# Transformer layers with windowed attention, dense and expert feed-forward blocks

A Trainium2 kernel in raw Bass, and a series of changes to it. Each change is traced through the code, then its result is given.

Each engine runs its own instruction stream, and semaphores order the streams. Most float32 matmuls are made of three float32r products of high and low parts, issued by `product`, while the scalar engine makes the high parts and the vector engine the low parts. In attention, each pair of heads goes through `NT` = 8 query tiles: `attend_pe` writes scores to banks 0 to 3, transposes probabilities into banks 4 to 7 and forms the PV product in `Y_OUT`. `attend_dve` takes the biased maximum with `tensor_tensor_reduce` and normalises, and `attend_act` does the exponentials; both share the copies out of PSUM. The semaphores `sc`, `ttr`, `nmax`, `ex`, `pn`, `tr`, `pt_hi`, `pt_lo`, `pv`, `y_a` and `y_d` count these steps per tile, or per tile and head.

## The inputs

The reference program's inputs, by name, type and shape:

~~~text
x: float32 [1, 1024, 1024]
norm1_l0: float32 [1024]
w_in_l0: float32 [1024, 2304]
rel_bias_a_l0: float32 [8, 513]
sinks_b_l0: float32 [8]
w_out_l0: float32 [1024, 1024]
norm2_l0: float32 [1024]
ffn_gate_l0: float32 [1024, 2816]
ffn_up_l0: float32 [1024, 2816]
ffn_down_l0: float32 [2816, 1024]
norm1_l1: float32 [1024]
w_in_l1: float32 [1024, 2048]
v_norm_l1: float32 [1024]
w_spatial_l1: float32 [8, 128, 128]
b_spatial_l1: float32 [8, 128]
w_out_l1: float32 [1024, 1024]
norm2_l1: float32 [1024]
router_l1: float32 [1024, 8]
exp_gate_l1: float32 [8, 1024, 3584]
exp_up_l1: float32 [8, 1024, 3584]
exp_down_l1: float32 [8, 3584, 1024]
t5_bias: float32 [32, 8]
final_norm: float32 [1024]
~~~

## The kernel

This version passes the check below. Parts that the changes do not touch are left out, as marked.

~~~python
from contextlib import ExitStack
import numpy as np
import concourse.bass as bass
from concourse import mybir
F32 = mybir.dt.float32
F32R = mybir.dt.float32r
U32 = mybir.dt.uint32
I32 = mybir.dt.int32
ALU = mybir.AluOpType
ACT = mybir.ActivationFunctionType
AX = mybir.AxisListType
P = 128
D = 1024
T = 1024
KD = D // P
HALF = T // 2
NT = T // P
CHUNK = 64
HD = 64
NEG = -1e30
EPS = 1e-6
LEFT_A, LEFT_B = 8, 1
TILES_A = (LEFT_A + 2) * CHUNK // P
TILES_B = 2
REL_CLIP = 256
PAIRS_A = PAIRS_B = 4
F_DENSE = 2816
F_EXP = 3584
NE = 8
NG = 8
CAP = 384
WIDTHS = (240, 256, 272, 288, 304, 336, CAP)
PIECES = -(-T // CAP)
NCAND = PIECES * NE
SLOTS = 2 * T + CAP
def t5_onehot():
    width = P + TILES_B * P - 1
    rel = TILES_B * P - 1 - np.arange(width)
    n = np.abs(rel)
    large = 8 + (np.log(np.maximum(n, 1).astype(np.float32) / np.float32(8))
                 / np.float32(np.log(128 / 8)) * np.float32(8)).astype(np.int32)
    large = np.minimum(large, 15)
    bucket = np.where(rel < 0, 16, 0) + np.where(n < 8, n, large)
    return (bucket[None, :] == np.arange(32)[:, None]).astype(np.float32)
EXT_A = P + TILES_A * P - 1
EXT_B = P + TILES_B * P - 1
def build(nc, io):
    ctx = ExitStack()
    with ctx:
        def sem(name):
            return ctx.enter_context(nc.semaphore(name))
        def sb(name, shape, dt=F32, scope=ctx):
            return scope.enter_context(nc.sbuf_tensor(name, shape, dt))
# ... lines 54 to 64 left out
        ps = ctx.enter_context(nc.psum_tensor("ps", [P, 8 * 512], F32))
        def bank(b, n=512, off=0):
            return ps[:, 512 * b + off:512 * b + off + n]
# ... lines 68 to 161 left out
        h_d = nc.dram_tensor("h_d", [P, KD, T], F32)
        xrow_d = nc.dram_tensor("xrow_d", [T, D], F32)
        hrow_d = nc.dram_tensor("hrow_d", [T, D], F32)
        yrow_d = nc.dram_tensor("yrow_d", [SLOTS, D], F32)
        tok_d = nc.dram_tensor("tok_d", [SLOTS, 1], U32)
        extA_d = nc.dram_tensor("extA_d", [8, EXT_A], F32)
        extB_d = nc.dram_tensor("extB_d", [8, EXT_B], F32)
        tabA_d = nc.dram_tensor("tabA_d", [8, P, TILES_A * P], F32)
        tabB_d = nc.dram_tensor("tabB_d", [8, P, TILES_B * P], F32)
# ... lines 171 to 182 left out
        sc, ttr, nmax, ex, es, st2, pn = (sem(n) for n in ("sc", "ttr", "nmax", "ex", "es", "st2", "pn"))
        tr, pt_hi, pt_lo, pv, y_a, y_d = (sem(n) for n in ("tr", "pt_hi", "pt_lo", "pv", "y_a", "y_d"))
        sp_hi, sp_lo, h_in, op_mm, op_add = (sem(n) for n in ("sp_hi", "sp_lo", "h_in", "op_mm", "op_add"))
        r_in, r_hi, r_lo, lg_mm, lg_cp, r_own, rk_mm = (sem(n) for n in ("r_in", "r_hi", "r_lo", "lg_mm", "lg_cp", "r_own", "rk_mm"))
# ... lines 187 to 192 left out
        f_got, f_out = ([sem(f"{n}{b}") for b in range(2)] for n in ("f_got", "f_out"))
        silu_done, mul_done, act_hi, act_lo, y_add = (sem(n) for n in ("silu_done", "mul_done", "act_hi", "act_lo", "y_add"))
        ws_in, ws_masked, ws_hi, ws_lo, g_in, h_st = (sem(n) for n in ("ws_in", "ws_masked", "ws_hi", "ws_lo", "g_in", "h_st"))
        v_gelu, v_sq, v_stat, v_norm, v_hi, v_lo = (sem(n) for n in ("v_gelu", "v_sq", "v_stat", "v_norm", "v_hi", "v_lo"))
        u_gelu, sv_mm, z_add, v_root = (sem(n) for n in ("u_gelu", "sv_mm", "z_add", "v_root")); tabw = sem("tabw")
        def load_units(sp, src, q, c):
            for j in (2 * c, 2 * c + 1):
                if not (isinstance(q, int) and q == 0):
                    sp.wait_ge(lo_done, 4 * q + j - 3)
                sp.dma_start(wraw[:, j], src[:, j - 2 * c]).then_inc(raw[j], 16)
        def hi_part(act, q, j):
            act.wait_ge(raw[j], 16 * q + 16)
            if not (isinstance(q, int) and q == 0):
                act.wait_ge(unit_used, 4 * q + j - 3)
            act.activation(wh[:, j], wraw[:, j], ACT.Copy).then_inc(hi_done, 1)
        def lo_part(dve, q, j):
            dve.wait_ge(hi_done, 4 * q + j + 1)
            dve.tensor_tensor(wl[:, j], wraw[:, j], wh[:, j].bitcast(F32),
                              ALU.subtract).then_inc(lo_done, 1)
        def product(pe, out, a_hi, a_lo, b_hi, b_lo, first, last):
            pe.matmul(out, a_hi, b_hi, start=first, stop=False)
            pe.matmul(out, a_hi, b_lo, start=False, stop=False)
            return pe.matmul(out, a_lo, b_hi, start=False, stop=last)
        def wtile(w, j, k):
            return w[:, j, k * P:(k + 1) * P]
        def norm_act(act, n, src, half, dst, whole=None):
            cols = slice(half * HALF, half * HALF + HALF)
            for k in range(KD):
                if 8 * n + k - 1 > 0:
                    act.wait_ge(n_squ, 8 * n + k - 1)
                act.activation(sq[:, k % 2], src[:, k, cols], ACT.Square).then_inc(n_sq, 1)
            act.wait_ge(n_squ, 8 * n + 8)
            act.activation(rs[:], bank(7), ACT.Sqrt, bias=epsc[:, 0:1], scale=1.0 / D).then_inc(n_rs, 1)
            for k in range(KD):
                act.wait_ge(n_t, 8 * n + k + 1)
                act.activation(dst(0, k), whole[:, k, cols] if whole else tb[:, k % 2], ACT.Copy).then_inc(n_hi, 1)
        def norm_dve(dve, n, src, half, g, dst, whole=None):
            cols = slice(half * HALF, half * HALF + HALF)
            dve.wait_ge(n_rs, n + 1)
            dve.reciprocal(rstd[:], rs[:]).then_inc(n_rstd, 1)
            dve.wait_ge(n_rstd, n + 1)
            def low(k):
                dve.wait_ge(n_hi, 8 * n + k + 1)
                dve.tensor_tensor(dst(1, k), whole[:, k, cols] if whole else tb[:, k % 2], dst(0, k).bitcast(F32), ALU.subtract).then_inc(n_lo, 1)
            for k in range(KD):
                if 8 * n + k - 1 > 0:
                    dve.wait_ge(n_lo, 8 * n + k - 1)
                dve.scalar_tensor_tensor(whole[:, k, cols] if whole else tb[:, k % 2], src[:, k, cols], gains[:, g, k:k + 1], rstd[:],
                                         ALU.mult, ALU.mult).then_inc(n_t, 1)
                if k >= 1:
                    low(k - 1)
            low(KD - 1)
        def norm_pe(pe, n):
            for k in range(KD):
                pe.wait_ge(n_sq, 8 * n + k + 1)
                pe.matmul(bank(7), ones[:], sq[:, k % 2], start=k == 0, stop=k == KD - 1).then_inc(n_squ, 1)
        def xdst(half):
            return lambda part, k: (xh, xl)[part][:, k, half * HALF:half * HALF + HALF]
        def proj_qk_pe(pe, q, j, b):
            pe.wait_ge(lo_done, 4 * q + j + 1)
            for half in range(2):
                c = slice(half * HALF, half * HALF + HALF)
                for k in range(KD):
                    mm = product(pe, bank(b + half), wtile(wh, j, k), wtile(wl, j, k), xh[:, k, c], xl[:, k, c],
                                 k == 0, k == KD - 1)
                mm.then_inc((bank_full, unit_used)[half], 1)
        def proj_v_pe(pe, q, j, b, units):
            pe.wait_ge(lo_done, 4 * q + j + units)
            for t in range(NT):
                o = bank(b + t // 4, P, P * (t % 4))
                c = slice(t * P, t * P + P)
                for k in range(KD):
                    mm = product(pe, o, xh[:, k, c], xl[:, k, c], wtile(wh, j, k), wtile(wl, j, k),
                                 k == 0, k == KD - 1)
                if t == 3:
                    mm.then_inc(bank_full, 1)
            mm.then_inc(unit_used, units)
        def evac_pairs(hi, lo, b):
            if len(hi.shape) == 3:
                return [(bank(b + g).rearrange("p (a c) -> p a c", c=P), hi[:, 4 * g:4 * g + 4], lo[:, 4 * g:4 * g + 4])
                        for g in range(2)]
            return [(bank(b + g), hi[:, g * HALF:g * HALF + HALF], lo[:, g * HALF:g * HALF + HALF]) for g in range(2)]
        def evac_act(act, m, used, hi, lo, b):
            for g, (src, h_, _) in enumerate(evac_pairs(hi, lo, b)):
                if g == 0:
                    act.wait_ge(bank_full, m + 1)
                else:
                    act.wait_ge(unit_used, used)
                act.activation(h_, src, ACT.Copy).then_inc(pj_hi, 1)
        def evac_dve(dve, e, hi, lo, b):
            for g, (src, h_, l_) in enumerate(evac_pairs(hi, lo, b)):
                dve.wait_ge(pj_hi, e + g + 1)
                dve.tensor_tensor(l_, src, h_.bitcast(F32), ALU.subtract).then_inc(pj_lo, 1)
        Y_OUT = bank(5, 256, 256)
        def tiles_of(t, n):
            return min(t + 1, n)
        def attend_pe(pe, p, e, n):
            def scores(t, h):
                nk = tiles_of(t, n)
                if t >= 1:
                    pe.wait_ge(ttr, 16 * p + 2 * t + h - 1)
                hp = slice(h * HD, h * HD + HD)
                tc = slice(t * P, t * P + P)
                k0 = (t + 1 - nk) * P
                for c0 in range(0, nk * P, 512):
                    w = min(512, nk * P - c0)
                    kc = slice(k0 + c0, k0 + c0 + w)
                    mm = product(pe, bank(2 * h, w, c0), qh[hp, tc], ql[hp, tc], kh[hp, kc], kl[hp, kc], True, True)
                mm.then_inc(sc, 1)
            pe.wait_ge(pj_lo, e)
            scores(0, 0)
            scores(0, 1)
            for t in range(NT):
                nk = tiles_of(t, n)
                if t + 1 < NT:
                    scores(t + 1, 0)
                    scores(t + 1, 1)
                if t >= 1:
                    pe.wait_ge(y_a, 8 * p + t)
                    pe.wait_ge(y_d, 8 * p + t)
                for h in range(2):
                    pe.wait_ge(pn, 16 * p + 2 * t + h + 1)
                    if t >= 1:
                        pe.wait_ge(pt_lo, 16 * p + 2 * t + h - 1)
                    for kk in range(nk):
                        mm = pe.transpose(bank(4 + 2 * h, P, P * kk), prob[:, t % 2, h, kk * P:kk * P + P], ident[:])
                    mm.then_inc(tr, 1)
                pe.wait_ge(pt_lo, 16 * p + 2 * t + 2)
                for kk in range(nk):
                    vt = t + 1 - nk + kk
                    mm = product(pe, Y_OUT, vh[:, vt], vl[:, vt], pth[:, :, kk * P:kk * P + P],
                                 ptl[:, :, kk * P:kk * P + P], kk == 0, kk == nk - 1)
                mm.then_inc(pv, 1)
            pe.wait_ge(ttr, 16 * p + 16)
            pe.wait_ge(pt_lo, 16 * p + 16)
            pe.wait_ge(y_a, 8 * p + 8)
            pe.wait_ge(y_d, 8 * p + 8)
        def attend_dve(dve, p, n, sink):
            def softmax_a(t, h):
                w = tiles_of(t, n) * P
                dve.wait_ge(sc, 16 * p + 2 * t + h + 1)
                if t == 0 and h == 0:
                    dve.wait_ge(bias_in, 16 * p + 16)
                    if sink:
                        dve.wait_ge(sink_cp, p - PAIRS_A + 1)
                if t >= 2:
                    dve.wait_ge(tr, 16 * p + 2 * t + h - 3)
                dve.sem_inc(past, 1)
                dve.tensor_tensor_reduce(prob[:, t % 2, h, 0:w], bank(2 * h, w), bias[:, h, (n * P - w):n * P],
                                         1.0 / 8, sinkp[:, h:h + 1] if sink else -3e38, ALU.add, ALU.max,
                                         stat[:, h, 0:1]).then_inc(ttr, 1)
                dve.wait_ge(ttr, 16 * p + 2 * t + h + 1)
                dve.tensor_scalar(stat[:, h, 1:2], stat[:, h, 0:1], -1.0, None, ALU.mult).then_inc(nmax, 1)
            def softmax_b(t, h):
                w = tiles_of(t, n) * P
                s = 16 * p + 2 * t + h
                dve.wait_ge(ex, s + 1)
                total = stat[:, h, 2:3]
                if sink:
                    dve.tensor_tensor(stat[:, h, 4:5], stat[:, h, 2:3], stat[:, h, 3:4], ALU.add).then_inc(es, 1)
                    dve.wait_ge(es, s - 16 * PAIRS_A + 1)
                    total = stat[:, h, 4:5]
                dve.reciprocal(stat[:, h, 5:6], total).then_inc(st2, 1)
                dve.wait_ge(st2, s + 1)
                dve.tensor_scalar(prob[:, t % 2, h, 0:w], prob[:, t % 2, h, 0:w], stat[:, h, 5:6], None,
                                  ALU.mult).then_inc(pn, 1)
            softmax_a(0, 0)
            softmax_a(0, 1)
            softmax_b(0, 0)
            softmax_b(0, 1)
            for t in range(NT):
                w = tiles_of(t, n) * P
                if t + 1 < NT:
                    softmax_a(t + 1, 0)
                    softmax_a(t + 1, 1)
                for h in range(2):
                    dve.wait_ge(pt_hi, 16 * p + 2 * t + h + 1)
                    dve.tensor_tensor(ptl[:, h, 0:w], bank(4 + 2 * h, w), pth[:, h, 0:w].bitcast(F32),
                                      ALU.subtract).then_inc(pt_lo, 1)
                if t + 1 < NT:
                    softmax_b(t + 1, 0)
                    softmax_b(t + 1, 1)
                dve.wait_ge(pv, 8 * p + t + 1)
                dve.tensor_copy(yT[HD:P, p, t * P:t * P + P], Y_OUT[HD:P, P:2 * P]).then_inc(y_d, 1)
        def attend_act(act, p, n, sink):
            if sink:
                act.activation(sinkp[:], sinks[:, bass.ds(2 * (p - PAIRS_A), 2)], ACT.Copy).then_inc(sink_cp, 1)
                act.wait_ge(sink_cp, p - PAIRS_A + 1)
            def exps(t, h):
                w = tiles_of(t, n) * P
                act.wait_ge(nmax, 16 * p + 2 * t + h + 1)
                if sink:
                    act.activation(stat[:, h, 3:4], sinkp[:, h:h + 1], ACT.Exp, bias=stat[:, h, 1:2])
                act.activation(prob[:, t % 2, h, 0:w], prob[:, t % 2, h, 0:w], ACT.Exp, bias=stat[:, h, 1:2],
                               accum_out=stat[:, h, 2:3]).then_inc(ex, 1)
            exps(0, 0)
            exps(0, 1)
            for t in range(NT):
                w = tiles_of(t, n) * P
                if t + 1 < NT:
                    exps(t + 1, 0)
                    exps(t + 1, 1)
                if t >= 1:
                    act.wait_ge(pv, 8 * p + t)
                for h in range(2):
                    act.wait_ge(tr, 16 * p + 2 * t + h + 1)
                    act.activation(pth[:, h, 0:w], bank(4 + 2 * h, w), ACT.Copy).then_inc(pt_hi, 1)
                act.wait_ge(pv, 8 * p + t + 1)
                act.activation(yT[0:HD, p, t * P:t * P + P], Y_OUT[0:HD, 0:P], ACT.Copy).then_inc(y_a, 1)
        def split_act(act, n):
            if n == 0:
                act.wait_ge(y_a, 64)
                act.wait_ge(y_d, 64)
            else:
                act.wait_ge(z_add, 32)
                act.wait_ge(unit_used, 4 * Q_OUT1)
            for k in range(KD):
                act.activation(xh[:, k], yT[:, k], ACT.Copy).then_inc(sp_hi, 1)
        def split_dve(dve, n):
            for k in range(KD):
                dve.wait_ge(sp_hi, 8 * n + k + 1)
                dve.tensor_tensor(xl[:, k], yT[:, k], xh[:, k].bitcast(F32), ALU.subtract).then_inc(sp_lo, 1)
        def out_proj_pe(pe, q0, n):
            with pe.Fori(0, 2) as i:
                for j in range(4):
                    proj_qk_pe(pe, i + q0, j, 2 * j)
                pe.wait_ge(op_add, 8 * i + (16 * n + 8))
        def out_proj_act(act, q0, n):
            with act.Fori(0, 2) as i:
                for j in range(4):
                    hi_part(act, i + (q0 + 1), j)
        def out_proj_dve(dve, q0, n):
            m0 = (M_OUT0, M_OUT1)[n]
            with dve.Fori(0, 2) as i:
                for j in range(4):
                    for half in range(2):
                        if half == 0:
                            dve.wait_ge(bank_full, 4 * i + (m0 + j + 1))
                        else:
                            dve.wait_ge(unit_used, 4 * i + (4 * q0 + j + 1))
                        o = hT[:, bass.ds(4 * i + j, 1), half * HALF:half * HALF + HALF].rearrange("p a t -> p (a t)")
                        dve.tensor_tensor(o, o, bank(2 * j + half), ALU.add).then_inc(op_add, 1)
                    lo_part(dve, i + (q0 + 1), j)
        def units(eng, q0, phi, n, body, first=0):
            full, rest = divmod(n, 4)
            if full:
                with eng.Fori(0, full) as i:
                    for r in range(4):
                        body(i + (q0 + (phi + r) // 4), (phi + r) % 4, 4 * i + (first + r))
            for r in range(4 * full, n):
                body(q0 + (phi + r) // 4, (phi + r) % 4, first + r)
        def gate_up_pe(pe, q0, phi, nf, n, xs, f0):
            def body(q, j, u):
                par, up = (j - phi) % 4 // 2, (j - phi) % 2
                pe.wait_ge(lo_done, 4 * q + j + 1)
                if up:
                    pe.wait_ge(mul_done, u + f0 + 1)
                else:
                    pe.wait_ge(silu_done, u + f0 + 1)
                for k in range(KD):
                    mm = product(pe, bank(2 * up + par, n), wtile(wh, j, k), wtile(wl, j, k),
                                 xs[0][:, k, 0:n], xs[1][:, k, 0:n], k == 0, k == KD - 1)
                mm.then_inc(unit_used, 1)
            tiles(pe, q0, phi, nf, body)
        def tiles(eng, q0, phi, nf, body):
            with eng.Fori(0, nf // 2) as i:
                for r in range(4):
                    body(i + (q0 + (phi + r) // 4), (phi + r) % 4, 2 * i + r // 2)
        def gate_up_act(act, q0, phi, nf, n, a_hi, f0, buf):
            def body(q, j, f):
                par, up = (j - phi) % 4 // 2, (j - phi) % 2
                if not up:
                    act.wait_ge(unit_used, 4 * q + j + 1)
                    act.wait_ge(act_lo, f + f0 + 1)
                    act.activation(buf[:, par, 0:n], bank(par, n), ACT.Silu).then_inc(silu_done, 1)
                hi_part(act, q + 1, j)
                if up:
                    act.wait_ge(mul_done, f + f0 + 3)
                    o = a_hi[:, bass.ds(f, 1), 0:n].rearrange("p a t -> p (a t)")
                    act.activation(o, buf[:, par, 0:n], ACT.Copy).then_inc(act_hi, 1)
            tiles(act, q0, phi, nf, body)
        def gate_up_dve(dve, q0, phi, nf, n, a_hi, a_lo, f0, buf):
            def body(q, j, f):
                par, up = (j - phi) % 4 // 2, (j - phi) % 2
                if up:
                    dve.wait_ge(silu_done, f + f0 + 3)
                    dve.wait_ge(unit_used, 4 * q + j + 1)
                    dve.tensor_tensor(buf[:, par, 0:n], buf[:, par, 0:n], bank(2 + par, n), ALU.mult).then_inc(mul_done, 1)
                lo_part(dve, q + 1, j)
                if up:
                    dve.wait_ge(act_hi, f + f0 + 1)
                    oh, ol = (a[:, bass.ds(f, 1), 0:n].rearrange("p a t -> p (a t)") for a in (a_hi, a_lo))
                    dve.tensor_tensor(ol, buf[:, par, 0:n], oh.bitcast(F32), ALU.subtract).then_inc(act_lo, 1)
            tiles(dve, q0, phi, nf, body)
        def down_pe(pe, q0, phi, nf, n, a_hi, a_lo, b):
            def body(q, j, u, first=False, last=False):
                pe.wait_ge(lo_done, 4 * q + j + 1)
                for ff in range(2):
                    rh, rl = (a[:, bass.ds(2 * u + ff, 1), 0:n].rearrange("p a t -> p (a t)") for a in (a_hi, a_lo))
                    for d in range(4):
                        c = slice(512 * ff + P * d, 512 * ff + P * d + P)
                        mm = product(pe, bank(b + d, n), wh[:, j, c], wl[:, j, c], rh, rl,
                                     first and ff == 0, last and ff == 1)
                mm.then_inc(unit_used, 1)
            nu = nf // 2
            body(q0, phi, 0, first=True)
            full = (nu - 2) // 4
            units(pe, q0 + (phi + 1) // 4, (phi + 1) % 4, 4 * full, body, first=1)
            for r in range(1 + 4 * full, nu):
                body(q0 + (phi + r) // 4, (phi + r) % 4, r, last=r == nu - 1)
        def feed_act(act, q0, phi, n):
            units(act, q0 + 1, phi, n, lambda q, j, u: hi_part(act, q, j))
        def feed_dve(dve, q0, phi, n):
            units(dve, q0 + 1, phi, n, lambda q, j, u: lo_part(dve, q, j))
        def at(u):
            return divmod(u, 4)
        NF_D = F_DENSE // P
        U_DENSE = 32
        PER_DENSE = 3 * NF_D
        Q_V = (U_DENSE + 2 * PER_DENSE) // 4
        Q_U, Q_OUT1, Q_MOE = Q_V + 2, Q_V + 4, Q_V + 6
        def dense_dst(part, k):
            return (xdh, xdl)[part][:, k]
        def dense_pe(pe):
            for half in range(2):
                u0 = U_DENSE + half * PER_DENSE
                norm_pe(pe, 2 + half)
                pe.wait_ge(n_lo, 8 * (3 + half))
                gate_up_pe(pe, *at(u0), NF_D, HALF, (xdh, xdl), half * NF_D)
                pe.wait_ge(act_lo, (half + 1) * NF_D + 2)
                down_pe(pe, *at(u0 + 2 * NF_D), NF_D, HALF, ah, al, 4)
                down_pe(pe, *at(u0 + 2 * NF_D + NF_D // 2), NF_D, HALF, ah, al, 0)
                pe.wait_ge(y_add, 8 * half + 8)
        def dense_act(act):
            for half in range(2):
                u0 = U_DENSE + half * PER_DENSE
                if half == 0:
                    act.wait_ge(op_add, 16)
                else:
                    act.wait_ge(y_add, 8)
                norm_act(act, 2 + half, hT, half, dense_dst)
                gate_up_act(act, *at(u0), NF_D, HALF, ah, half * NF_D, st)
                feed_act(act, *at(u0 + 2 * NF_D), NF_D)
        def dense_dve(dve):
            for half in range(2):
                u0 = U_DENSE + half * PER_DENSE
                norm_dve(dve, 2 + half, hT, half, 1, dense_dst)
                gate_up_dve(dve, *at(u0), NF_D, HALF, ah, al, half * NF_D, st)
                for part in range(2):
                    u1 = u0 + 2 * NF_D + part * (NF_D // 2)
                    feed_dve(dve, *at(u1), NF_D // 2)
                    dve.wait_ge(unit_used, u1 + NF_D // 2)
                    for d in range(4):
                        o = hT[:, 4 * part + d, half * HALF:half * HALF + HALF]
                        dve.tensor_tensor(o, o, bank((4, 0)[part] + d), ALU.add).then_inc(y_add, 1)
        def mix_pe(pe):
            norm_pe(pe, 4)
            norm_pe(pe, 5)
            pe.wait_ge(n_lo, 48)
            for half in range(2):
                if half == 1:
                    pe.wait_ge(v_gelu, NT)
                for j in range(4):
                    pe.wait_ge(lo_done, 4 * (Q_V + half) + j + 1)
                    for kk in range(2):
                        k = 2 * j + kk
                        for t in range(NT):
                            c = slice(t * P, t * P + P)
                            mm = product(pe, bank(t), xh[:, k, c], xl[:, k, c], wh[:, j, 512 * kk:512 * kk + 512],
                                         wl[:, j, 512 * kk:512 * kk + 512], k == 0, k == KD - 1)
                    mm.then_inc(unit_used, 1)
            pe.wait_ge(v_gelu, 2 * NT)
            pe.wait_ge(ws_lo, 1)
            with pe.Fori(0, 2) as i:
                for j in range(4):
# ... lines 568 to 573 left out
                    for t in range(NT):
                        mm = product(pe, bank(b + 2 + t // 4, P, P * (t % 4)), vgh[:, t], vgl[:, t], wgh, wgl, True, True)
                    mm.then_inc(sv_mm, 1)
                pe.wait_ge(z_add, 16 * i + 16)
            pe.wait_ge(sp_lo, 2 * KD)
            out_proj_pe(pe, Q_OUT1, 1)
        def mix_act(act):
# ... lines 581 to 593 left out
            act.wait_ge(v_stat, 1)
            act.activation(vstat[:, 3], vstat[:, 2], ACT.Sqrt, bias=epsc[:, 0:1], scale=1.0 / D).then_inc(v_root, 1)
            act.wait_ge(v_norm, NT)
            with act.Fori(0, 2) as i:
# ... lines 598 to 657 left out
        R_GATE, R_SENT = 6, 7 + NT
        def route_pe(pe):
# ... lines 660 to 663 left out
            for t in range(NT):
                c = slice(t * P, t * P + P)
                for k in range(KD):
                    e = slice(k * NE, k * NE + NE)
                    mm = product(pe, bank(6, NE, t * NE), xh[:, k, c], xl[:, k, c], rwh[:, e], rwl[:, e], k == 0, k == KD - 1)
            mm.then_inc(lg_mm, 1)
            for b in range(32):
                if b >= 4:
                    pe.wait_ge(row_cp, b - 3)
                src = (yT, hT)[b // 16]
                for i in range(4):
                    mm = pe.transpose(bank(b % 4, P, P * i), src[:, 4 * (b % 2) + i, b % 16 // 2 * P:b % 16 // 2 * P + P], ident[:])
                mm.then_inc(tr_mm, 1)
                if b == 8:
                    pe.wait_ge(r_own, R_SENT)
                    pe.matmul(bank(5, NT * NE), below[:], sent[:].rearrange("p t e -> p (t e)"), start=True, stop=False)
                    pe.matmul(bank(5, NT * NE), ones[:], before[:, 0:NT].rearrange("p t e -> p (t e)"), start=False, stop=True)
                    pe.matmul(bank(4, NE), ones[:], before[:, NT], start=True, stop=True).then_inc(rk_mm, 1)
        def route_act(act):
            act.wait_ge(op_add, 32)
# ... lines 684 to 705 left out
            def own(ins):
                n[0] += 1
                ins.then_inc(r_own, 1)
                dve.wait_ge(r_own, n[0])
# ... lines 710 to 764 left out
        def route_pool(pool):
# ... lines 766 to 773 left out
            pool.iota(iota8[:], [[0, NT], [1, NE]], base=0, channel_multiplier=0,
                      allow_small_or_imprecise_dtypes=True).then_inc(r_cst, 1)
            pool.iota(tokid[:], [[P, NT]], base=0, channel_multiplier=1).then_inc(r_cst, 1)
            pool.iota(icnt[:], [[1, NCAND + 1]], base=1, channel_multiplier=0,
                      allow_small_or_imprecise_dtypes=True).then_inc(r_cst, 1)
            pool.memset(gt[:], 0.0).then_inc(r_cst, 1)
            pool.dma_start(rw[:], io["router"]).then_inc(r_in, 16)
# ... lines 781 to 783 left out
            for t in range(NT):
                for c in range(2):
                    pool.indirect_dma_start(tok_d[:], bass.IndirectOffsetOnAxis(ap=slot[:, c, t:t + 1], axis=0),
                                            tokid[:, t:t + 1], None).then_inc(tok_st, 16)
            pool.wait_ge(tok_st, 16 * 2 * NT)
            for b in range(4):
                pool.wait_ge(row_st[b], 16 * 8)
        def fetch_rows(pool, it, base):
            pool.dma_start(tokl[:], tok_d[bass.ds(base, CAP)].rearrange("(s p) a -> p (s a)", p=P),
                           allow_slow_non_contiguous=True).then_inc(list_in, 16)
            pool.wait_ge(list_in, 16 * it + 16)
            pool.sem_inc(past, 1)
            for s_ in range(CAP // P):
                pool.indirect_dma_start(xg[:, s_], None, xrow_d[:],
                                        bass.IndirectOffsetOnAxis(ap=tokl[:, s_:s_ + 1], axis=0)).then_inc(x_got, 16)
        def turn_x_pe(pe, it):
            pe.wait_ge(x_got, 48 * it + 48)
            for k in range(KD):
                if k >= 4:
                    pe.wait_ge(x_lo, 8 * it + (k - 3))
                for s_ in range(CAP // P):
                    mm = pe.transpose(bank(k % 4, P, P * s_), xg[:, s_, k * P:k * P + P], ident[:])
                mm.then_inc(xt_mm, 1)
        def turn_x_act(act, it):
            for k in range(KD):
                act.wait_ge(xt_mm, 8 * it + (k + 1))
                act.activation(exh[:, k], bank(k % 4, CAP), ACT.Copy).then_inc(x_hi, 1)
        def turn_x_dve(dve, it):
            for k in range(KD):
                dve.wait_ge(x_hi, 8 * it + (k + 1))
                dve.tensor_tensor(exl[:, k], bank(k % 4, CAP), exh[:, k].bitcast(F32), ALU.subtract).then_inc(x_lo, 1)
        NF_E = F_EXP // P
        TURNS_E = 3 * NF_E // 4
# ... lines 817 to 819 left out
        def down_e(half):
            u = 2 * NF_E + half * (NF_E // 2)
            return u // 4, u % 4
        def rows_y_pe(pe, it, half):
            pe.wait_ge(y_cp, 8 * it + (4 * half + 4))
            for s_ in range(CAP // P):
                if half == 1:
                    pe.wait_ge(yst_cp, 6 * it + (s_ + 1))
                for d in range(4):
                    mm = pe.transpose(bank(4 + s_, P, P * d), ybuf[:, d, s_ * P:s_ * P + P], ident[:])
                mm.then_inc(yt_mm, 1)
        def item_pe(pe, it, n):
            q = it * TURNS_E + Q_MOE
            f0 = it * NF_E + F0
            gate_up_pe(pe, q, 0, NF_E, n, (exh, exl), f0)
            pe.wait_ge(act_lo, f0 + (NF_E + 2))
            d0, d1 = down_e(0), down_e(1)
            down_pe(pe, q + d0[0], d0[1], NF_E, n, mah, mal, 4)
# ... lines 838 to 843 left out
        def rows_y_act(act, it, half, n, base):
# ... lines 845 to 852 left out
            dst = yrow_d[bass.ds(base, 2 * P), c].rearrange("(s p) d -> p s d", p=P)
            act.dma_start(dst, yst[:, 0:2]).then_inc(y_st, 16 if tail else 32)
            if tail:
                act.dma_start(yrow_d[bass.ds(base + 2 * P, tail), c], yst[0:tail, 2]).then_inc(y_st, 16)
        Y0 = 16
        def item_act(act, it, n, base):
            q = it * TURNS_E + Q_MOE
            f0 = it * NF_E + F0
            gate_up_act(act, q, 0, NF_E, n, mah, f0, mst)
            d0, d1 = down_e(0), down_e(1)
            feed_act(act, q + d0[0], d0[1], NF_E // 2)
            turn_x_act(act, it + 1)
            rows_y_act(act, it, 0, n, base)
            feed_act(act, q + d1[0], d1[1], NF_E // 2)
            rows_y_act(act, it, 1, n, base)
# ... lines 868 to 880 left out
        YT0 = 3
        def by_width(eng, tokens, item):
            def choose(widths):
                if len(widths) == 1:
                    item(widths[0])
                    return
                with eng.If_lt(eng.to_reg(tokens), widths[0] + 1):
                    item(widths[0])
                with eng.Else():
                    choose(widths[1:])
            choose(WIDTHS)
        def end_pool(pool):
            pool.wait_ge(items_done, 1)
            pool.dma_start(fg[:], io["final_norm"].partition_broadcast(P)).then_inc(f_in, 16)
            for t in range(NT):
                if t >= 2:
                    pool.wait_ge(f_sq, t - 1)
                b = t % 2
                pool.dma_start(hr[:, b], hrow_d[t * P:t * P + P]).then_inc(f_got[b], 16)
                for c, y in ((0, y1), (1, y2)):
                    pool.indirect_dma_start(y[:, b], None, yrow_d[0:2 * T],
                                            bass.IndirectOffsetOnAxis(ap=slot[:, c, t:t + 1], axis=0)).then_inc(f_got[b], 16)
        def end_dve(dve):
            def finish(t):
                b = t % 2
                dve.wait_ge(f_root, t + 1)
                dve.reciprocal(fstat[:, 2, t:t + 1], fstat[:, 1, t:t + 1]).then_inc(f_own, 1)
                dve.wait_ge(f_own, t + 1)
                dve.scalar_tensor_tensor(fo[:, b], fo[:, b], fstat[:, 2, t:t + 1], fg[:], ALU.mult, ALU.mult).then_inc(f_norm, 1)
# ... lines 910 to 921 left out
        def end_act(act):
            for t in range(NT):
                act.wait_ge(f_add, 2 * t + 2)
                act.activation(hr[:, t % 2], fo[:, t % 2], ACT.Square, accum_out=fstat[:, 0, t:t + 1]).then_inc(f_sq, 1)
                act.wait_ge(f_sq, t + 1)
                act.activation(fstat[:, 1, t:t + 1], fstat[:, 0, t:t + 1], ACT.Sqrt, bias=epsc[:, 0:1],
                               scale=1.0 / D).then_inc(f_root, 1)
        def end_sync(sp):
            for t in range(NT):
                sp.wait_ge(f_norm, t + 1)
                sp.dma_start(io["out"][t * P:t * P + P], fo[:, t % 2]).then_inc(f_out[t % 2], 16)
            for b in range(2):
                sp.wait_ge(f_out[b], 16 * NT // 2)
        QB = 4
        QO = 6
        E_B, M_B = 6 * PAIRS_A, 3 * PAIRS_A
# ... lines 938 to 943 left out
            def src(u):
                return w[bass.ds(u, 2)].rearrange("u p c -> p u c")
# ... lines 946 to 962 left out
            def src_e(e, i, c):
                return we[bass.ds(e * (3 * NF_E) + 4 * i + 2 * c, 2)].rearrange("u p c -> p u c")
# ... lines 965 to 978 left out
        def _(pool):
# ... lines 980 to 997 left out
            for tab, q0, k0, n in ((tabA_d, 0, TILES_A * P - CHUNK, CHUNK), (tabA_d, CHUNK, 0, CHUNK),
                                   (tabB_d, 0, TILES_B * P - CHUNK, CHUNK), (tabB_d, 0, 0, CHUNK), (tabB_d, CHUNK, 0, P)):
                pool.dma_start(tab[:, q0:q0 + CHUNK, k0:k0 + n].rearrange("h p m -> p h m"), never[:, :, 0:n]).then_inc(tab_st, 16)
            pool.wait_ge(tab_st, 80)
            pool.wait_ge(n_lo, 16)
            pool.dma_start(sinks[:], io["sinks"].rearrange("(a n) -> a n", a=1).partition_broadcast(P)).then_inc(sink_in, 16)
            pool.dma_start(bias[:], tabA_d[0:2].rearrange("h p m -> p h m")).then_inc(bias_in, 16)
            with pool.Fori(1, PAIRS_A) as i:
                pool.wait_ge(ttr, 16 * i)
                pool.sem_inc(past, 1)
                pool.dma_start(bias[:], tabA_d[bass.ds(2 * i, 2)].rearrange("h p m -> p h m")).then_inc(bias_in, 16)
            with pool.Fori(0, PAIRS_B) as i:
                pool.wait_ge(ttr, 16 * i + 16 * PAIRS_A)
                pool.sem_inc(past, 1)
                pool.dma_start(bias[:, :, 0:TILES_B * P],
# ... lines 1013 to 1037 left out
        def _(pe):
            pe.wait_ge(cst, 4)
            pe.wait_ge(setup_in, 48)
            pe.matmul(bank(6)[0:8, 0:EXT_B], t5s[:], onehot[:], start=True, stop=True).then_inc(t5_mm, 1)
            norm_pe(pe, 0)
            norm_pe(pe, 1)
# ... lines 1044 to 1116 left out
        def _(dve):
# ... lines 1118 to 1121 left out
            dve.memset(never[:], 8 * NEG).then_inc(ext_ready, 1)
            dve.tensor_scalar(col8[:], relr[:, 0:1], 8.0, None, ALU.mult).then_inc(tabw, 1)
            dve.wait_ge(tabw, 2)
            far = EXT_A - (P + REL_CLIP)
            dve.tensor_scalar(extA[:, 0:far], extA[:, 0:far], col8[:, 0:1], None, ALU.add).then_inc(ext_ready, 1)
            dve.tensor_scalar(extA[:, far:EXT_A], relr[:, 0:EXT_A - far], 8.0, None, ALU.mult).then_inc(ext_ready, 1)
            dve.wait_ge(t5_mm, 1)
            dve.tensor_scalar(extB[:], bank(6)[0:8, 0:EXT_B], 8.0, None, ALU.mult).then_inc(ext_ready, 1)
            for j in range(4):
                lo_part(dve, 0, j)
# ... lines 1132 to 1171 left out
_SHAPE = (1, T, D)
def _pe_tiles(w):
    k, n = w.shape
    return w.reshape(k // P, P, n // P, P).transpose(2, 1, 0, 3).reshape(n // P, P, k)
def _row_units(w, cols):
    k, n = w.shape
    u = 1024 // cols
    return w.reshape(k // (u * P), u, P, n // cols, cols).transpose(3, 0, 2, 1, 4).reshape(-1, P, 1024)
def _expert_units(a):
    out = np.empty((NE, 3 * F_EXP // P, P, 1024), np.float32)
    for e in range(NE):
        n = 2 * F_EXP // P
        out[e, 0:n:2] = _pe_tiles(a["exp_gate_l1"][e])
        out[e, 1:n:2] = _pe_tiles(a["exp_up_l1"][e])
        out[e, n:] = _row_units(a["exp_down_l1"][e], 512)
    return out.reshape(-1, P, 1024)
# ... lines 1188 to 1216 left out
def kernel(**inputs):
    import concourse.bacc as bacc
    from concourse.bass_utils import run_bass_kernel_spmd as run
    nc = bacc.Bacc("TRN2", target_bir_lowering=False, num_devices=1)
    arrays = lay_out(inputs)
    io = {n: nc.dram_tensor("in_" + n, v.shape, mybir.dt.from_np(v.dtype), kind="ExternalInput").ap() for n, v in arrays.items()}
    io["out"] = nc.dram_tensor("out", (T, D), F32, kind="ExternalOutput").ap()
    build(nc, io)
    r = run(nc, [{"in_" + n: v for n, v in arrays.items()}], core_ids=[0])
    return r.results[0]["out"].reshape(_SHAPE)
~~~

## The check

Each version is built for the chip and then run in the instruction-level simulator with its race detector on. The run must end, and the outputs must be finite and agree with the reference within bounds. A version can fail by a data race (a PSUM bank conflict among them), a semaphore race, a deadlock, NaN or inf, wrong values, a read of memory that it has not written, or a refusal by the build. The simulator fills memory that was never written with NaN and refuses most reads of bytes that still belong to an earlier tile.

## Change 1, to the kernel above

~~~diff
--- before.py
+++ after.py
@@ -283,7 +283,7 @@
             for g, (src, h_, l_) in enumerate(evac_pairs(hi, lo, b)):
                 dve.wait_ge(pj_hi, e + g + 1)
                 dve.tensor_tensor(l_, src, h_.bitcast(F32), ALU.subtract).then_inc(pj_lo, 1)
-        Y_OUT = bank(5, 256, 256)
+        Y_OUT = bank(1, 256, 256)
         def tiles_of(t, n):
             return min(t + 1, n)
         def attend_pe(pe, p, e, n):
@@ -291,6 +291,9 @@
                 nk = tiles_of(t, n)
                 if t >= 1:
                     pe.wait_ge(ttr, 16 * p + 2 * t + h - 1)
+                if t >= 3 and h == 0:
+                    pe.wait_ge(y_a, 8 * p + t - 2)
+                    pe.wait_ge(y_d, 8 * p + t - 2)
                 hp = slice(h * HD, h * HD + HD)
                 tc = slice(t * P, t * P + P)
                 k0 = (t + 1 - nk) * P
@@ -300,16 +303,11 @@
                     mm = product(pe, bank(2 * h, w, c0), qh[hp, tc], ql[hp, tc], kh[hp, kc], kl[hp, kc], True, True)
                 mm.then_inc(sc, 1)
             pe.wait_ge(pj_lo, e)
-            scores(0, 0)
-            scores(0, 1)
+            for t in range(2):
+                scores(t, 0)
+                scores(t, 1)
             for t in range(NT):
                 nk = tiles_of(t, n)
-                if t + 1 < NT:
-                    scores(t + 1, 0)
-                    scores(t + 1, 1)
-                if t >= 1:
-                    pe.wait_ge(y_a, 8 * p + t)
-                    pe.wait_ge(y_d, 8 * p + t)
                 for h in range(2):
                     pe.wait_ge(pn, 16 * p + 2 * t + h + 1)
                     if t >= 1:
@@ -317,6 +315,12 @@
                     for kk in range(nk):
                         mm = pe.transpose(bank(4 + 2 * h, P, P * kk), prob[:, t % 2, h, kk * P:kk * P + P], ident[:])
                     mm.then_inc(tr, 1)
+                if t + 2 < NT:
+                    scores(t + 2, 0)
+                    scores(t + 2, 1)
+                elif t >= 1:
+                    pe.wait_ge(y_a, 8 * p + t)
+                    pe.wait_ge(y_d, 8 * p + t)
                 pe.wait_ge(pt_lo, 16 * p + 2 * t + 2)
                 for kk in range(nk):
                     vt = t + 1 - nk + kk
~~~

The change moves `Y_OUT` to the upper half of bank 1 and has `attend_pe` issue `scores` two tiles ahead, with the `y_a` and `y_d` waits moved accordingly. Two things are to be checked: whether every `scores` and PV matmul in bank 1 follows the last reads there, and whether `softmax_a`'s read of `bank(2 * h, w)` is kept apart from the `Y_OUT` copy in `attend_act`.

`Y_OUT = bank(1, 256, 256)` shares bank 1 with head 0's scores once `w` exceeds 512; with `TILES_A` = 5 that is w = 640, from tile 4 on. `scores(t, 0)` waits for `ttr` at 16p + 2t - 1, the reduce of tile t - 1, and for `y_a` and `y_d` at 8p + t - 2, the copies through tile t - 3. The PV product of tile t - 2 is issued behind these waits. So each matmul in bank 1 follows the last reads there.

`softmax_a(4, 0)` stands in vector iteration 3, behind iteration 2's wait for `pv` at 8p + 3. Its own waits are `sc` at 16p + 9 and `tr` at 16p + 5, and the tensor engine issues both sources before tile 2's PV product. The scalar copy of tile 2 waits for the same `pv` count.

`scores(4, 0)` waited for `y_a` at 8p + 2 only, tiles 0 and 1. The scalar read of partitions 0 to 63 and the vector read of all 128 are therefore unordered in bank 1. The Trainium skill's "PSUM — Partial Sum Buffer" counts two reads at disjoint columns as a collision.

Verdict: it fails with a data race.

Result: the version failed with a data race.

~~~text
PsumBankConflict: PSUM bank conflict (core 0): DVE READ(ps) and the earlier Activation READ(ps) both use PSUM bank 1, partitions 0-31, and nothing orders them: the earlier instruction is Activation instruction #65 and engine DVE is only synchronized with Activation instructions through #64. Two engines may not access one 2048-byte PSUM bank within the same 32-partition quadrant at the same time, reads included and whether or not their bytes overlap (here partitions 0-63 on Activation and 0-127 on DVE): the bank is one single-ported RAM per partition and the hardware does not arbitrate. On trn2 the NEFF runs to completion and NRT reports TRAINIUM_NC_ERROR_TYPE_PSUM_COLLISION (NRT_EXEC_COMPLETED_WITH_ERR, code 1004), a colliding read can return corrupted data and a colliding Activation or DVE write is mostly dropped; measured for every pairing of a PE write, an Activation read or write and a DVE read or write in one block, clean across quadrants and across banks. Order the two with a semaphore wait, or put them on different banks. (neuron-cc's scheduler fences such pairs, in a pass concourse does not run; Tile serializes the accesses to each PSUM bank.)
[cut]
~~~

## Change 2, to the kernel above

~~~diff
--- before.py
+++ after.py
@@ -283,33 +283,36 @@
             for g, (src, h_, l_) in enumerate(evac_pairs(hi, lo, b)):
                 dve.wait_ge(pj_hi, e + g + 1)
                 dve.tensor_tensor(l_, src, h_.bitcast(F32), ALU.subtract).then_inc(pj_lo, 1)
-        Y_OUT = bank(5, 256, 256)
+        Y_OUT = bank(3, 256)
+        def score_out(h, w, c0=0, n=None):
+            at = c0 if h == 0 else c0 + (3 * 512 - w if w > 512 else 2 * 512)
+            return ps[:, at:at + (n or w)]
         def tiles_of(t, n):
             return min(t + 1, n)
         def attend_pe(pe, p, e, n):
-            def scores(t, h):
+            def scores(t):
+                w = tiles_of(t, n) * P
+                if t >= 1:
+                    pe.wait_ge(ttr, 16 * p + 2 * t)
+                tc = slice(t * P, t * P + P)
+                def part(h, c0, m):
+                    hp = slice(h * HD, h * HD + HD)
+                    k0 = (t + 1) * P - w + c0
+                    kc = slice(k0, k0 + m)
+                    return product(pe, score_out(h, w, c0, m), qh[hp, tc], ql[hp, tc], kh[hp, kc], kl[hp, kc], True, True)
+                if w > 512:
+                    part(0, 512, w - 512)
+                    part(1, 0, w - 512)
+                    part(0, 0, 512).then_inc(sc, 1)
+                    part(1, w - 512, 512).then_inc(sc, 1)
+                else:
+                    for h in range(2):
+                        part(h, 0, w).then_inc(sc, 1)
+            pe.wait_ge(pj_lo, e)
+            for t in range(2):
+                scores(t)
+            for t in range(NT):
                 nk = tiles_of(t, n)
-                if t >= 1:
-                    pe.wait_ge(ttr, 16 * p + 2 * t + h - 1)
-                hp = slice(h * HD, h * HD + HD)
-                tc = slice(t * P, t * P + P)
-                k0 = (t + 1 - nk) * P
-                for c0 in range(0, nk * P, 512):
-                    w = min(512, nk * P - c0)
-                    kc = slice(k0 + c0, k0 + c0 + w)
-                    mm = product(pe, bank(2 * h, w, c0), qh[hp, tc], ql[hp, tc], kh[hp, kc], kl[hp, kc], True, True)
-                mm.then_inc(sc, 1)
-            pe.wait_ge(pj_lo, e)
-            scores(0, 0)
-            scores(0, 1)
-            for t in range(NT):
-                nk = tiles_of(t, n)
-                if t + 1 < NT:
-                    scores(t + 1, 0)
-                    scores(t + 1, 1)
-                if t >= 1:
-                    pe.wait_ge(y_a, 8 * p + t)
-                    pe.wait_ge(y_d, 8 * p + t)
                 for h in range(2):
                     pe.wait_ge(pn, 16 * p + 2 * t + h + 1)
                     if t >= 1:
@@ -317,6 +320,11 @@
                     for kk in range(nk):
                         mm = pe.transpose(bank(4 + 2 * h, P, P * kk), prob[:, t % 2, h, kk * P:kk * P + P], ident[:])
                     mm.then_inc(tr, 1)
+                if t + 2 < NT:
+                    scores(t + 2)
+                if t >= 1:
+                    pe.wait_ge(y_a, 8 * p + t)
+                    pe.wait_ge(y_d, 8 * p + t)
                 pe.wait_ge(pt_lo, 16 * p + 2 * t + 2)
                 for kk in range(nk):
                     vt = t + 1 - nk + kk
@@ -338,7 +346,7 @@
                 if t >= 2:
                     dve.wait_ge(tr, 16 * p + 2 * t + h - 3)
                 dve.sem_inc(past, 1)
-                dve.tensor_tensor_reduce(prob[:, t % 2, h, 0:w], bank(2 * h, w), bias[:, h, (n * P - w):n * P],
+                dve.tensor_tensor_reduce(prob[:, t % 2, h, 0:w], score_out(h, w), bias[:, h, (n * P - w):n * P],
                                          1.0 / 8, sinkp[:, h:h + 1] if sink else -3e38, ALU.add, ALU.max,
                                          stat[:, h, 0:1]).then_inc(ttr, 1)
                 dve.wait_ge(ttr, 16 * p + 2 * t + h + 1)
@@ -356,22 +364,22 @@
                 dve.wait_ge(st2, s + 1)
                 dve.tensor_scalar(prob[:, t % 2, h, 0:w], prob[:, t % 2, h, 0:w], stat[:, h, 5:6], None,
                                   ALU.mult).then_inc(pn, 1)
-            softmax_a(0, 0)
-            softmax_a(0, 1)
-            softmax_b(0, 0)
-            softmax_b(0, 1)
+            def both(step, t):
+                step(t, 0)
+                step(t, 1)
+            both(softmax_a, 0)
+            both(softmax_b, 0)
+            both(softmax_a, 1)
             for t in range(NT):
                 w = tiles_of(t, n) * P
-                if t + 1 < NT:
-                    softmax_a(t + 1, 0)
-                    softmax_a(t + 1, 1)
                 for h in range(2):
                     dve.wait_ge(pt_hi, 16 * p + 2 * t + h + 1)
                     dve.tensor_tensor(ptl[:, h, 0:w], bank(4 + 2 * h, w), pth[:, h, 0:w].bitcast(F32),
                                       ALU.subtract).then_inc(pt_lo, 1)
                 if t + 1 < NT:
-                    softmax_b(t + 1, 0)
-                    softmax_b(t + 1, 1)
+                    both(softmax_b, t + 1)
+                if t + 2 < NT:
+                    both(softmax_a, t + 2)
                 dve.wait_ge(pv, 8 * p + t + 1)
                 dve.tensor_copy(yT[HD:P, p, t * P:t * P + P], Y_OUT[HD:P, P:2 * P]).then_inc(y_d, 1)
         def attend_act(act, p, n, sink):
@@ -385,18 +393,19 @@
                     act.activation(stat[:, h, 3:4], sinkp[:, h:h + 1], ACT.Exp, bias=stat[:, h, 1:2])
                 act.activation(prob[:, t % 2, h, 0:w], prob[:, t % 2, h, 0:w], ACT.Exp, bias=stat[:, h, 1:2],
                                accum_out=stat[:, h, 2:3]).then_inc(ex, 1)
-            exps(0, 0)
-            exps(0, 1)
+            for t in range(2):
+                exps(t, 0)
+                exps(t, 1)
             for t in range(NT):
                 w = tiles_of(t, n) * P
-                if t + 1 < NT:
-                    exps(t + 1, 0)
-                    exps(t + 1, 1)
                 if t >= 1:
                     act.wait_ge(pv, 8 * p + t)
                 for h in range(2):
                     act.wait_ge(tr, 16 * p + 2 * t + h + 1)
                     act.activation(pth[:, h, 0:w], bank(4 + 2 * h, w), ACT.Copy).then_inc(pt_hi, 1)
+                if t + 2 < NT:
+                    exps(t + 2, 0)
+                    exps(t + 2, 1)
                 act.wait_ge(pv, 8 * p + t + 1)
                 act.activation(yT[0:HD, p, t * P:t * P + P], Y_OUT[0:HD, 0:P], ACT.Copy).then_inc(y_a, 1)
         def split_act(act, n):
~~~

The change packs both heads' scores into banks 0 to 2 through `score_out`, moves `Y_OUT` to bank 3, and runs `scores`, `softmax_a` and `exps` two tiles ahead. Two things are to be checked: whether the heads' column ranges stay disjoint, bank-contained and covered by `sc` and `ttr` at every width, and whether the new order keeps each `stat` and `prob` value until its last reader without a wait cycle.

At w up to 512, `score_out` puts head 0 in bank 0 and head 1 in bank 2. At w = 640, head 0 has columns 0 to 639 and head 1 has 896 to 1535; the four parts are 512-639, 896-1023, 0-511 and 1024-1535, each within one bank. Each `sc` increment sits on its head's last part, and `ttr` at 16p + 2t covers both reduces of tile t - 1. The ranges are disjoint and covered.

`softmax_a(t + 2)` follows `softmax_b(t + 1)`, which waited for `ex`, and waits for tile t's `tr`, so `stat` and `prob` are free. `scores(t + 2)` precedes the `pt_lo` wait and `exps(t + 2)` follows `pt_hi` of t, so no circle closes.

Bank 1, columns 512 to 1023, takes both `part(0, 512, w - 512)` and `part(1, 0, w - 512)`, issued back to back with no wait. `hp` gives them rows 0-63 and 64-127, two row tiles that the array runs concurrently, each writing all 128 partitions. By the Trainium skill's "PSUM — Partial Sum Buffer", row tiles of one tiling mode writing one bank and quadrant collide.

Verdict: it fails with a data race.

Result: the version failed with a data race.

~~~text
PsumBankConflict: PSUM bank conflict (core 0): PE WRITE(ps) and the earlier PE WRITE(ps) both use PSUM bank 1, partitions 0-31, and nothing orders them: the earlier instruction is PE instruction #353 and engine PE is only synchronized with PE instructions through #338. PSUM collision: two Tensor Engine matmuls from different row tiles (stationary operands at SBUF partitions 0 and 64, tiling mode 64x128) write the same PSUM bank quadrant (partitions 0-127 and 0-127) without ordering. The PE array runs different row tiles of one tiling mode concurrently; on trn2 this is NRT error 1004 (PSUM_COLLISION) at 4 or more fp32 columns per matmul and silently wrong sums at 1-2 columns. Order the two with a semaphore wait, or put them on different banks. (neuron-cc's scheduler fences such pairs, in a pass concourse does not run; Tile serializes the accesses to each PSUM bank.)
[cut]
~~~

## Change 3, to the kernel above

~~~diff
--- before.py
+++ after.py
@@ -337,7 +337,6 @@
                         dve.wait_ge(sink_cp, p - PAIRS_A + 1)
                 if t >= 2:
                     dve.wait_ge(tr, 16 * p + 2 * t + h - 3)
-                dve.sem_inc(past, 1)
                 dve.tensor_tensor_reduce(prob[:, t % 2, h, 0:w], bank(2 * h, w), bias[:, h, (n * P - w):n * P],
                                          1.0 / 8, sinkp[:, h:h + 1] if sink else -3e38, ALU.add, ALU.max,
                                          stat[:, h, 0:1]).then_inc(ttr, 1)
@@ -358,10 +357,10 @@
                                   ALU.mult).then_inc(pn, 1)
             softmax_a(0, 0)
             softmax_a(0, 1)
-            softmax_b(0, 0)
-            softmax_b(0, 1)
             for t in range(NT):
                 w = tiles_of(t, n) * P
+                softmax_b(t, 0)
+                softmax_b(t, 1)
                 if t + 1 < NT:
                     softmax_a(t + 1, 0)
                     softmax_a(t + 1, 1)
@@ -369,9 +368,6 @@
                     dve.wait_ge(pt_hi, 16 * p + 2 * t + h + 1)
                     dve.tensor_tensor(ptl[:, h, 0:w], bank(4 + 2 * h, w), pth[:, h, 0:w].bitcast(F32),
                                       ALU.subtract).then_inc(pt_lo, 1)
-                if t + 1 < NT:
-                    softmax_b(t + 1, 0)
-                    softmax_b(t + 1, 1)
                 dve.wait_ge(pv, 8 * p + t + 1)
                 dve.tensor_copy(yT[HD:P, p, t * P:t * P + P], Y_OUT[HD:P, P:2 * P]).then_inc(y_d, 1)
         def attend_act(act, p, n, sink):
@@ -446,15 +442,17 @@
                 par, up = (j - phi) % 4 // 2, (j - phi) % 2
                 pe.wait_ge(lo_done, 4 * q + j + 1)
                 if up:
-                    pe.wait_ge(mul_done, u + f0 + 1)
+                    pe.wait_ge(mul_done, up_index(u) + f0 + 1)
                 else:
-                    pe.wait_ge(silu_done, u + f0 + 1)
+                    pe.wait_ge(silu_done, up_index(u) + f0 + 1)
                 for k in range(KD):
                     mm = product(pe, bank(2 * up + par, n), wtile(wh, j, k), wtile(wl, j, k),
                                  xs[0][:, k, 0:n], xs[1][:, k, 0:n], k == 0, k == KD - 1)
                 mm.then_inc(unit_used, 1)
             tiles(pe, q0, phi, nf, body)
-        def tiles(eng, q0, phi, nf, body):
+        def up_index(f):
+            return f
+        def tiles(eng, q0, phi, nf, body, whole=None):
             with eng.Fori(0, nf // 2) as i:
                 for r in range(4):
                     body(i + (q0 + (phi + r) // 4), (phi + r) % 4, 2 * i + r // 2)
~~~

The change drops `dve.sem_inc(past, 1)` from `softmax_a`, moves `softmax_b(t, h)` to the top of the vector loop, and adds an identity `up_index` and an unused `tiles` parameter. Two things are to be checked: whether `tensor_tensor_reduce` and every user of `past` remain valid without that increment, and whether the new place of `softmax_b` leaves the `ex`, `pn` and `pv` waits free of a cycle.

`tensor_tensor_reduce` still stands behind its waits on `sc` and `tr`, and on `bias_in` at each pair's start, and still increments `ttr`, which the next line awaits. The removed line only added to `past`, and no printed line waits for `past`. `fetch_rows` and the bias loops add to that semaphore from the pool engine, so its value mixes two engines and names no step of the softmax. The reduce loses no ordering.

In vector iteration t, `softmax_b(t, h)` needs `ex` of t. `exps` of t opens scalar iteration t - 1 (or is the prologue) and needs `nmax` of t, made by `softmax_a` one vector iteration earlier. `pn` of t then frees the transposes. `softmax_a(t + 1, h)` needs `sc` of t + 1, issued at the top of PE iteration t on `ttr` of t. That gives `nmax` of t + 1, so scalar iteration t passes `exps` and reaches `pt_hi`; the vector subtract gives `pt_lo`, and PV gives `pv`. PV(t) needs nothing from `softmax_b(t + 1)`, so no circle closes.

`up_index(u)` returns `u`, and `whole` has a default, so the feed-forward counts stay the same.

Verdict: it passes the check.

Result: the version passed the check.

## Change 4, to the kernel above

~~~diff
--- before.py
+++ after.py
@@ -283,7 +283,7 @@
             for g, (src, h_, l_) in enumerate(evac_pairs(hi, lo, b)):
                 dve.wait_ge(pj_hi, e + g + 1)
                 dve.tensor_tensor(l_, src, h_.bitcast(F32), ALU.subtract).then_inc(pj_lo, 1)
-        Y_OUT = bank(5, 256, 256)
+        Y_OUT = bank(1, 256, 256)
         def tiles_of(t, n):
             return min(t + 1, n)
         def attend_pe(pe, p, e, n):
@@ -291,6 +291,9 @@
                 nk = tiles_of(t, n)
                 if t >= 1:
                     pe.wait_ge(ttr, 16 * p + 2 * t + h - 1)
+                if t >= 3 and h == 0:
+                    pe.wait_ge(y_a, 8 * p + t - 2)
+                    pe.wait_ge(y_d, 8 * p + t - 2)
                 hp = slice(h * HD, h * HD + HD)
                 tc = slice(t * P, t * P + P)
                 k0 = (t + 1 - nk) * P
@@ -300,16 +303,11 @@
                     mm = product(pe, bank(2 * h, w, c0), qh[hp, tc], ql[hp, tc], kh[hp, kc], kl[hp, kc], True, True)
                 mm.then_inc(sc, 1)
             pe.wait_ge(pj_lo, e)
-            scores(0, 0)
-            scores(0, 1)
+            for t in range(2):
+                scores(t, 0)
+                scores(t, 1)
             for t in range(NT):
                 nk = tiles_of(t, n)
-                if t + 1 < NT:
-                    scores(t + 1, 0)
-                    scores(t + 1, 1)
-                if t >= 1:
-                    pe.wait_ge(y_a, 8 * p + t)
-                    pe.wait_ge(y_d, 8 * p + t)
                 for h in range(2):
                     pe.wait_ge(pn, 16 * p + 2 * t + h + 1)
                     if t >= 1:
@@ -317,6 +315,12 @@
                     for kk in range(nk):
                         mm = pe.transpose(bank(4 + 2 * h, P, P * kk), prob[:, t % 2, h, kk * P:kk * P + P], ident[:])
                     mm.then_inc(tr, 1)
+                if t + 2 < NT:
+                    scores(t + 2, 0)
+                    scores(t + 2, 1)
+                elif t >= 1:
+                    pe.wait_ge(y_a, 8 * p + t)
+                    pe.wait_ge(y_d, 8 * p + t)
                 pe.wait_ge(pt_lo, 16 * p + 2 * t + 2)
                 for kk in range(nk):
                     vt = t + 1 - nk + kk
@@ -337,6 +341,8 @@
                         dve.wait_ge(sink_cp, p - PAIRS_A + 1)
                 if t >= 2:
                     dve.wait_ge(tr, 16 * p + 2 * t + h - 3)
+                    if h == 0:
+                        dve.wait_ge(y_a, 8 * p + t - 1)
                 dve.sem_inc(past, 1)
                 dve.tensor_tensor_reduce(prob[:, t % 2, h, 0:w], bank(2 * h, w), bias[:, h, (n * P - w):n * P],
                                          1.0 / 8, sinkp[:, h:h + 1] if sink else -3e38, ALU.add, ALU.max,
~~~

The change moves `Y_OUT` into bank 1, issues `scores` two tiles ahead with shifted `y_a` and `y_d` waits, and adds a `y_a` wait to `softmax_a`. Two things are to be checked: whether that wait separates the vector read of `bank(2 * h, w)` from the scalar read of `Y_OUT` without a cycle, and whether every PV product starts after the previous `Y_OUT` copies.

`softmax_a(t, 0)` now waits for `y_a` at 8p + t - 1, the scalar copies through tile t - 2. It reads bank 1 when w = 640, from tile 4 on. The following scalar read there, tile t - 1, waits for its `pv`. For t up to 6 that PV product is issued behind `scores(t + 1, 0)`, which waits for `ttr` at 16p + 2t + 1, this very reduce. For t = 7, PV(6) waits for `pt_lo` at 16p + 14, and the vector engine issues those subtracts after awaiting tile 7's `ttr`. So the reads are ordered on both sides. The copy of tile t - 2 needs its `pv`, which the vector engine has already awaited in iteration t - 2, and `exps(t - 1)`, whose `nmax` is made; no circle closes.

PV(t) for t = 1 to 5 stands behind `scores(t + 2, 0)`, whose waits include `y_a` and `y_d` at 8p + t, all copies through tile t - 1. For t = 6 and 7 the `elif` branch waits for the same counts. For t = 0, the closing waits of `attend_pe` brought both counts to 8p before the pair began.

Verdict: it passes the check.

Result: the version passed the check.

## Change 5, on top of change 4

~~~diff
--- before.py
+++ after.py
@@ -291,9 +291,6 @@
                 nk = tiles_of(t, n)
                 if t >= 1:
                     pe.wait_ge(ttr, 16 * p + 2 * t + h - 1)
-                if t >= 3 and h == 0:
-                    pe.wait_ge(y_a, 8 * p + t - 2)
-                    pe.wait_ge(y_d, 8 * p + t - 2)
                 hp = slice(h * HD, h * HD + HD)
                 tc = slice(t * P, t * P + P)
                 k0 = (t + 1 - nk) * P
~~~

The change removes the waits on `y_a` and `y_d` that `scores` made from the fourth tile on. Two things are to be checked: whether the `ttr` wait in `scores`, through the `y_a` wait in `softmax_a`, orders bank 1 writes after the scalar copy of `Y_OUT`, and whether the same `ttr` wait orders them and the PV product after the vector copy.

`scores(u, 0)` keeps its wait for `ttr` at 16p + 2u - 1, the reduce of `softmax_a(u - 1, 0)`. For u - 1 of at least 2, that step first waits for `y_a` at 8p + u - 2, the scalar copies through tile u - 3. Bank 1 is written by scores only from u = 4 on, and the last PV product before them is tile u - 3's. The removed `y_a` wait asked for the same count, so the order after the scalar copy stands.

The vector copy of tile u - 3 ends vector iteration u - 3, and `softmax_a(u - 1, 0)` opens the next. The copy reads PSUM from partition 64, the reduce from partition 0, with only waits and `sem_inc` between. By the Trainium skill's "VectorE: DVE Perf Modes", an instruction whose PSUM input starts in another quadrant than the last one is held until all earlier vector instructions finish. So `ttr` follows the vector copy too.

PV(t) for t = 1 to 5 is issued behind `scores(t + 2, 0)` and inherits both orders through tile t - 1. Tiles 6 and 7 keep the explicit `elif` waits, and tile 0 follows the previous pair's closing waits.

Verdict: it passes the check.

Result: the version passed the check.

## Change 6, on top of change 4

~~~diff
--- before.py
+++ after.py
@@ -303,11 +303,16 @@
                     mm = product(pe, bank(2 * h, w, c0), qh[hp, tc], ql[hp, tc], kh[hp, kc], kl[hp, kc], True, True)
                 mm.then_inc(sc, 1)
             pe.wait_ge(pj_lo, e)
-            for t in range(2):
-                scores(t, 0)
-                scores(t, 1)
+            scores(0, 0)
+            scores(0, 1)
             for t in range(NT):
                 nk = tiles_of(t, n)
+                if t + 1 < NT:
+                    scores(t + 1, 0)
+                    scores(t + 1, 1)
+                if t >= 1:
+                    pe.wait_ge(y_a, 8 * p + t)
+                    pe.wait_ge(y_d, 8 * p + t)
                 for h in range(2):
                     pe.wait_ge(pn, 16 * p + 2 * t + h + 1)
                     if t >= 1:
~~~

The change cuts the `scores` prologue in `attend_pe` to tile 0 and adds `scores(t + 1, h)` with `y_a` and `y_d` waits at the loop top. Two things are to be checked: whether each tile and head is issued by `scores` exactly once so that `sc` counts match `softmax_a`, and whether no score matmul writes `bank(2 * h, w, c0)` while `softmax_a` may still read it.

The prologue of `attend_pe` now issues scores for tile 0, and the loop top issues `scores(t + 1, h)` for t = 0 to 6. The version it starts from also issues `scores(t + 2, h)` behind the transposes for t = 0 to 5, and those lines remain. A pair thus raises `sc` by 2 + 14 + 12 = 28, where `softmax_a` counts 16; tiles 2 to 7 are issued twice.

Iteration 0 issues `scores(2, 0)`, then PV(0). Iteration 1 opens with `scores(2, 0)` again. Its single wait is `ttr` at 16p + 3, the reduce of tile 1, already met by the first issue; the `y_a` test begins at t = 3. So it rewrites bank 0 right behind PV(0).

On the vector engine, `softmax_a(2, 0)` waits for `sc` at 16p + 5, given by the first issue, `tr` at 16p + 1, and `y_a` at 8p + 1, which follows PV(0). None of these covers the second issue, so the reduce may read `bank(2 * h, w)` in bank 0 while the tensor engine writes it. The surplus counts would also release tile 3's reduce early, but tile 2 comes first.

Verdict: it fails with a data race.

Result: the version failed with a data race.

~~~text
PsumBankConflict: PSUM bank conflict (core 0): DVE READ(ps) and the earlier PE WRITE(ps) both use PSUM bank 0, partitions 0-31, and nothing orders them: the earlier instruction is PE instruction #331 and engine DVE is only synchronized with PE instructions through #328. Two engines may not access one 2048-byte PSUM bank within the same 32-partition quadrant at the same time, reads included and whether or not their bytes overlap (here partitions 0-127 on PE and 0-127 on DVE): the bank is one single-ported RAM per partition and the hardware does not arbitrate. On trn2 the NEFF runs to completion and NRT reports TRAINIUM_NC_ERROR_TYPE_PSUM_COLLISION (NRT_EXEC_COMPLETED_WITH_ERR, code 1004), a colliding read can return corrupted data and a colliding Activation or DVE write is mostly dropped; measured for every pairing of a PE write, an Activation read or write and a DVE read or write in one block, clean across quadrants and across banks. Order the two with a semaphore wait, or put them on different banks. (neuron-cc's scheduler fences such pairs, in a pass concourse does not run; Tile serializes the accesses to each PSUM bank.)
[cut]
~~~
